# A change to a kernel

A Trainium2 kernel in Tile. Each change is traced through the code before it is run; then its result is given, and at the end why.

## The inputs

From the reference program:

~~~python
D_MODEL = 1024
BATCH = 1
SEQ = 512
DEPTH = 2
MLA_HEADS = 4
MLA_Q_LORA = 384
MLA_KV_LORA = 256
MLA_NOPE_DIM = 128
MLA_ROPE_DIM = 64
MLA_V_DIM = 128
MLA_WIDTH = MLA_HEADS * MLA_V_DIM
ROPE_THETA = 10000.0
Q_BLOCK = 128
MLSTM_HEADS = 4
MLSTM_HEAD_DIM = 64
MLSTM_WIDTH = MLSTM_HEADS * MLSTM_HEAD_DIM
MLSTM_CONV = 5
MLSTM_CHUNK = 64
FNET_GROUPS = 4
FNET_GROUP_DIM = 64
FNET_WIDTH = FNET_GROUPS * FNET_GROUP_DIM
MIX_WIDTH = MLA_WIDTH + MLSTM_WIDTH + FNET_WIDTH
IN_SPLITS = (MLA_Q_LORA, MLA_KV_LORA, MLA_ROPE_DIM, MLSTM_WIDTH, MLSTM_WIDTH, MLSTM_WIDTH, 4 * MLSTM_HEADS, FNET_WIDTH)
D_IN = MLA_Q_LORA + MLA_KV_LORA + MLA_ROPE_DIM + 3 * MLSTM_WIDTH + 4 * MLSTM_HEADS + FNET_WIDTH
D_FF = 2816
PLE_DIM = 256
EPS = 1e-6
kernel_name = 'hybrid_mla_mlstm_fnet_macaron_encoder'
~~~

The reference program's inputs, by name, type and shape:

~~~text
x: float32 [1, 512, 1024]
p: float32 [2, 1, 512, 256]
positions: int32 [1, 512]
ffn1_norm: float32 [2, 1024]
ffn1_w_gate: float32 [2, 1024, 2816]
ffn1_w_up: float32 [2, 1024, 2816]
ffn1_w_down: float32 [2, 2816, 1024]
mix_norm: float32 [2, 1024]
w_in: float32 [2, 1024, 1744]
mla_q_norm: float32 [2, 384]
mla_w_uq: float32 [2, 384, 768]
mla_kv_norm: float32 [2, 256]
mla_w_ukv: float32 [2, 256, 1024]
mlstm_conv_w: float32 [2, 5, 256]
mlstm_conv_b: float32 [2, 256]
mlstm_w_q: float32 [2, 4, 64, 64]
mlstm_w_k: float32 [2, 4, 64, 64]
mlstm_i_bias: float32 [2, 2, 4]
mlstm_f_bias: float32 [2, 2, 4]
mlstm_head_norm: float32 [2, 256]
mlstm_skip: float32 [2, 256]
fnet_w: float32 [2, 4, 64, 64]
fnet_b: float32 [2, 256]
w_out: float32 [2, 1024, 1024]
ffn2_norm: float32 [2, 1024]
ffn2_w_gate: float32 [2, 1024, 2816]
ffn2_w_up: float32 [2, 1024, 2816]
ffn2_w_down: float32 [2, 2816, 1024]
ple_gate_norm: float32 [2, 1024]
ple_w_gate: float32 [2, 1024, 1024]
ple_w_proj: float32 [2, 256, 1024]
ple_post_norm: float32 [2, 1024]
final_norm: float32 [1024]
~~~

## The kernel

This version passes the check below.

~~~python
import math
from contextlib import ExitStack
import numpy as np
import concourse.bass as bass
import concourse.tile as tile
from concourse import mybir
from concourse._compat import with_exitstack
F32 = mybir.dt.float32
F32R = mybir.dt.float32r
I32 = mybir.dt.int32
AF = mybir.ActivationFunctionType
ALU = mybir.AluOpType
AX = mybir.AxisListType
P = 128
L = 2
D = 1024
T = 512
NT = T // P
NK = D // P
DFF = 2816
NF = DFF // P
QL = 384
KVL = 256
NH = 4
PLE = 256
EPS = 1e-6
HALF = T // 2
NB = HALF + 2
CHUNK = 8 * P
MLA_SCALE = (128 + 64) ** -0.5
_G = {}
_off = 0
for _n, _w in (("ffn1", 8), ("mix", 8), ("ffn2", 8), ("pleg", 8), ("post", 8), ("qn", 3), ("kvn", 2),
               ("cw", 10), ("cb", 2), ("hn", 2), ("skip", 2), ("fb", 2), ("ifb", 16)):
    _G[_n] = (_off, _w)
    _off += _w
GW = _off
NG = L * GW + 8
C_ID = 0
C_ID2 = C_ID + P
C_DFT = C_ID2 + 64
C_INV = C_DFT + 2 * P
C_SGN = C_INV + 1
C_N = C_SGN + 1
TWO_PI = 2.0 * math.pi
_c1 = math.floor(TWO_PI * 2 ** 9) / 2 ** 9
_c2 = math.floor((TWO_PI - _c1) * 2 ** 21) / 2 ** 21
_c3 = TWO_PI - _c1 - _c2
CH = {}
_n = 0
def _chunks(name, count):
    global _n
    CH[name] = _n
    _n += count
_chunks("f1gu", 2 * NF)
_chunks("f1d", NF)
_chunks("inN", 3)
_chunks("inT", 10)
_chunks("inF", 2)
_chunks("small", 1)
_chunks("ukvv", 1)
_chunks("uqr", 1)
_chunks("ukq", NH)
_chunks("out", 8)
_chunks("f2gu", 2 * NF)
_chunks("f2d", NF)
_chunks("proj", 2)
_chunks("gate", 8)
NCH = _n
@with_exitstack
def trunk(ctx: ExitStack, tc, xT, pT, pos, W, gains, cst, dftc, out):
    nc = tc.nc
    pools = lambda name, bufs, **kw: ctx.enter_context(tc.tile_pool(name=name, bufs=bufs, **kw))
    cp = pools("cp", 1)
    hp = pools("hp", 1)
    xp = pools("xp", 1)
    wp = pools("wp", 3)
    sp = pools("sp", 2)
    ps = pools("ps", 4, space=bass.MemoryType.PSUM)
    def bank(tag="ps"):
        return ps.tile([P, T], F32, tag=tag, name=tag)
    mm = nc.tensor.matmul
    V, S, G = nc.vector, nc.scalar, nc.gpsimd
    gv = cp.tile([P, NG], F32, name="gv")
    nc.scalar.dma_start(gv, gains)
    cs = cp.tile([P, C_N], F32, name="cs")
    ident = cs[:, C_ID:C_ID + P]
    ones = cp.tile([P, 1], F32, name="ones")
    V.memset(ones, 1.0)
    identr = cp.tile([P, P], F32R, name="identr")
    ident2 = cp.tile([P, 64], F32R, name="ident2")
    mask = cp.tile([P, 2 * P], F32R, name="mask")
    def late_constants():
        S.copy(identr, ident)
        S.copy(ident2, cs[:, C_ID2:C_ID2 + 64])
        m = sp.tile([P, T], F32, tag="sq", name="m", bufs=1)[:, 0:2 * P]
        V.memset(m, 0.0)
        for d in range(2):
            b = m[:, d * P:(d + 1) * P]
            sgn = 1 if d == 0 else -1
            G.affine_select(b, b, pattern=[[sgn, P]], compare_op=ALU.is_ge, fill=-1e30, base=0, channel_multiplier=-sgn)
        S.copy(mask, m)
    def gcol(l, name, i=0):
        o, _ = _G[name]
        c = l * GW + o + i
        return gv[:, c:c + 1]
    def lo_of(lo, x, hi):
        V.tensor_tensor(lo, x, hi.bitcast(F32), op=ALU.subtract)
    def split(hi, lo, x):
        S.copy(hi, x)
        lo_of(lo, x, hi)
    ahead = {}
    def stream(l, c, width=CHUNK):
        if (l, c) in ahead:
            return ahead.pop((l, c))
        raw = wp.tile([P, width], F32, tag="wraw", name="wraw", bufs=3)
        nc.sync.dma_start(raw, W[l, c, :, 0:width])
        hi = wp.tile([P, width], F32R, tag="whi", name="whi")
        lo = wp.tile([P, width], F32R, tag="wlo", name="wlo")
        split(hi, lo, raw)
        return hi, lo
    def mm3(o, wh, wl, xh, xl, first, last):
        mm(o, wh, xh, start=first, stop=False)
        mm(o, wh, xl, start=False, stop=False)
        mm(o, wl, xh, start=False, stop=last)
    def rsqrt(y, v, n):
        s = sp.tile([P, n], I32, tag="rs_i", name="rs_i")
        V.tensor_single_scalar(s, v.bitcast(I32), 1, op=ALU.arith_shift_right)
        g = sp.tile([P, n], I32, tag="rs_g", name="rs_g")
        V.tensor_scalar(g, s, -1.0, 1597463007.0, op0=ALU.mult, op1=ALU.add)
        g = g.bitcast(F32)
        for i in range(3):
            a = sp.tile([P, n], F32, tag="rs_a", name="rs_a")
            V.scalar_tensor_tensor(a, g, -0.5, g, op0=ALU.mult, op1=ALU.mult)
            V.tensor_tensor(a, a, v, op=ALU.mult)
            t = y if i == 2 else sp.tile([P, n], F32, tag="rs_y", name="rs_y")
            V.scalar_tensor_tensor(t, a, 1.5, g, op0=ALU.add, op1=ALU.mult)
            g = t
    class Norm:
        def __init__(self, n):
            self.n, self.acc = n, None
        def add(self, x):
            if self.acc is None:
                self.acc = sp.tile([P, T], F32, tag="sqacc", name="sqacc")
                S.activation(self.acc, x, AF.Square)
            else:
                sq = sp.tile([P, T], F32, tag="sq", name="sq", bufs=1)
                S.activation(sq, x, AF.Square)
                V.tensor_tensor(self.acc, self.acc, sq, op=ALU.add)
        def tok(self):
            pt = bank("pm")
            for c in range(NT):
                mm(pt[:, c:c + 1], self.acc[:, c * P:(c + 1) * P], ones, start=True, stop=True)
            var = sp.tile([P, NT], F32, tag="var", name="var")
            V.tensor_scalar(var, pt[:, 0:NT], 1.0 / self.n, EPS, op0=ALU.mult, op1=ALU.add)
            r = sp.tile([P, NT], F32, tag="rtok", name="rtok", bufs=4)
            rsqrt(r, var, NT)
            return r
        def bc(self, r, scale=1.0):
            pb = bank("pm")
            for c in range(NT):
                mm(pb[:, c * P:(c + 1) * P], r[:, c:c + 1].to_broadcast([P, P]), ident, start=True, stop=True)
            rb = sp.tile([P, T], F32, tag="rbc", name="rbc", bufs=3)
            S.activation(rb, pb, AF.Copy, scale=scale)
            return rb
    cosT = cp.tile([P, T], F32, name="cosT")
    sinT = cp.tile([P, T], F32, name="sinT")
    def rope_tables():
        def tile(tag, dt=F32, bufs=None):
            return sp.tile([P, T], dt, tag=tag, name="rope", bufs=bufs)
        pi = tile("sq", I32, 1)
        nc.scalar.dma_start(pi, pos)
        r = tile("rbc", bufs=3)
        V.tensor_copy(r, pi)
        V.tensor_scalar(r, r, cs[:, C_INV:C_INV + 1], None, op0=ALU.mult)
        k = tile("rbc", bufs=3)
        V.tensor_scalar(k, r, 1.0 / TWO_PI, None, op0=ALU.mult)
        big = 1.5 * 2.0 ** 23
        V.tensor_scalar(k, k, big, None, op0=ALU.add)
        V.tensor_scalar(k, k, -big, None, op0=ALU.add)
        k1 = tile("sqacc")
        big1 = 1.5 * 2.0 ** 34
        V.tensor_scalar(k1, k, big1, None, op0=ALU.add)
        V.tensor_scalar(k1, k1, -big1, None, op0=ALU.add)
        k0 = tile("sqacc")
        V.tensor_tensor(k0, k, k1, op=ALU.subtract)
        for m, cc in ((k1, _c1), (k0, _c1), (k1, _c2), (k0, _c2), (k, _c3)):
            V.scalar_tensor_tensor(r, m, -cc, r, op0=ALU.mult, op1=ALU.add)
        V.tensor_scalar(r, r, math.pi, -math.pi, op0=ALU.min, op1=ALU.max)
        sn = tile("sq", bufs=1)
        S.activation(sn, r, AF.Sin)
        S.activation(r, r, AF.Sin, scale=0.5)
        V.tensor_scalar(sinT, sn, cs[:, C_SGN:C_SGN + 1], None, op0=ALU.mult)
        V.tensor_tensor(r, r, r, op=ALU.mult)
        V.tensor_scalar(cosT, r, -2.0, 1.0, op0=ALU.mult, op1=ALU.add)
    h = hp.tile([P, NK, T], F32, name="h")
    class Stage:
        def __init__(self, g):
            self.g, self.norm = g, Norm(D)
            self.hi, self.lo = [None] * NK, [None] * NK
        def chunk(self, m, norm=True):
            xh = xp.tile([P, T], F32R, tag="xh", name="xh", bufs=NK)
            S.activation(xh, h[:, m], AF.Copy, scale=self.g(m))
            xl = xp.tile([P, T], F32R, tag="xl", name="xl", bufs=NK)
            V.scalar_tensor_tensor(xl, h[:, m], self.g(m), xh.bitcast(F32), op0=ALU.mult, op1=ALU.subtract)
            self.hi[m], self.lo[m] = xh, xl
            if norm:
                self.norm.add(h[:, m])
        def tok(self):
            self.rt = self.norm.tok()
        def bc(self):
            self.rb = self.norm.bc(self.rt)
    def blocks(o, hi, lo, st, base=0):
        for k in range(NK):
            b = slice((base + k) * P, (base + k + 1) * P)
            mm3(o, hi[:, b], lo[:, b], st.hi[k], st.lo[k], k == 0, k == NK - 1)
    def ffn(l, cgu, cd, st, nxt, first=False):
        with tc.tile_pool(name="ap", bufs=2) as ap:
            acts, todo = [], []
            ready = 2 if first else 0
            def gated(pg, pu):
                t = ap.tile([P, T], F32, tag="t", name="t")
                V.tensor_tensor(t, pg, st.rb, op=ALU.mult)
                S.activation(t, t, AF.Silu)
                a = ap.tile([P, T], F32, tag="a", name="a")
                V.tensor_tensor(a, pu, t, op=ALU.mult)
                ah = ap.tile([P, T], F32R, tag="ah", name="ah", bufs=NF)
                al = ap.tile([P, T], F32R, tag="al", name="al", bufs=NF)
                split(ah, al, a)
                acts.append((ah, al))
            for f in range(NF):
                ps2 = []
                for i in range(2):
                    wh, wl = stream(l, cgu + 2 * f + i)
                    ps2.append(bank("pm" if i else "ps"))
                    blocks(ps2[i], wh, wl, st)
                    if 2 * f + i == ready:
                        st.tok()
                    if 2 * f + i == ready + 1:
                        st.bc()
                todo.append(ps2)
                if 2 * f + 1 > ready:
                    for x in todo:
                        gated(*x)
                    todo = []
                if first and f == 3:
                    late_constants()
                    rope_tables()
            cur, at = None, -1
            for m in range(NK):
                py = bank("pm" if m % 2 else "ps")
                for f in range(NF):
                    b = m * NF + f
                    if b // 8 != at:
                        at = b // 8
                        cur = stream(l, cd + at)
                    c = slice((b % 8) * P, (b % 8 + 1) * P)
                    mm3(py, cur[0][:, c], cur[1][:, c], acts[f][0], acts[f][1], f == 0, f == NF - 1)
                y = ap.tile([P, T], F32, tag="t", name="t")
                V.tensor_tensor(y, py, st.rb, op=ALU.mult)
                V.scalar_tensor_tensor(h[:, m], y, 0.5, h[:, m], op0=ALU.mult, op1=ALU.add)
                nxt.chunk(m)
    def mix(l, st, nxt):
        with tc.tile_pool(name="mp", bufs=1) as mp:
            SLOTS = {"t2": 5, "tm": 3, "w1": 6, "sx": 4, "cx": 4, "m": 6, "hs": 2, "lat": 10}
            def t2(name, tag="t2", dt=F32):
                return mp.tile([P, T], dt, tag=tag, name=name, bufs=SLOTS[tag])
            def pair(name, tag):
                return t2(name + "h", tag, F32R), t2(name + "l", tag, F32R)
            def xpair():
                return (xp.tile([P, T], F32R, tag="xh", name="xh", bufs=NK),
                        xp.tile([P, T], F32R, tag="xl", name="xl", bufs=NK))
            def inT(i, tag="ps"):
                wh, wl = stream(l, CH["inT"] + i)
                pt = bank(tag)
                blocks(pt, wh, wl, st)
                return pt
            ys = [None] * NK
            def tokens(first, n, width, after=()):
                per = -(-NK // n)
                pns = [bank() for _ in range(NT)]
                for k in range(NK):
                    if k % per == 0:
                        wh, wl = stream(l, first + k // per, width * min(per, NK - k))
                    b = slice((k % per) * width, (k % per + 1) * width)
                    for c in range(NT):
                        ts = slice(c * P, (c + 1) * P)
                        xh, xl, pn = st.hi[k][:, ts], st.lo[k][:, ts], pns[c][:, 0:width]
                        mm(pn, xh, wh[:, b], start=k == 0, stop=False)
                        mm(pn, xh, wl[:, b], start=False, stop=False)
                        mm(pn, xl, wh[:, b], start=False, stop=k == NK - 1)
                    if k in after:
                        after[k]()
                return pns
            va = mp.tile([P, NT, NH, 65], F32, name="va")
            V.memset(va[:, :, :, 64:65], 1.0)
            g16 = mp.tile([P, NT, 16], F32, name="g16")
            o = l * GW + _G["ifb"][0]
            pns = tokens(CH["inN"], 3, 272, {3: st.tok, 6: st.bc})
            pmx = [inT(j, "pm") for j in range(2)]
            for c in range(NT):
                V.scalar_tensor_tensor(g16[:, c], pns[c][:, 256:272], st.rt[:, c:c + 1], gv[:, o:o + 16],
                                       op0=ALU.mult, op1=ALU.add)
                S.activation(va[:, c, :, 0:64], pns[c][:, 0:256].rearrange("p (h d) -> p h d", d=64), AF.Copy,
                             scale=st.rt[:, c:c + 1])
            plat = [inT(4), inT(5)]
            f8 = g16[:, :, 8:16]
            na = mp.tile([P, NT, 8], F32, name="na")
            V.scalar_tensor_tensor(na, f8, -1.0, f8, op0=ALU.mult, op1=ALU.min)
            S.activation(na, na, AF.Exp)
            S.activation(na, na, AF.Ln, bias=1.0)
            gp = mp.tile([P, NT, 2, 2, 32], F32, name="gp")
            V.memset(gp, 0.0)
            V.tensor_copy(gp[:, :, 0, :, 0:4], g16[:, :, 0:8].rearrange("p c (d h) -> p c d h", d=2))
            for d in range(2):
                V.scalar_tensor_tensor(gp[:, :, 1, d, 0:4], f8[:, :, 4 * d:4 * d + 4], 0.0, na[:, :, 4 * d:4 * d + 4],
                                       op0=ALU.min, op1=ALU.subtract)
            def row(name):
                return t2(name, "w1")[0:64]
            zrow = row("zrow")[:, 0:P]
            V.memset(zrow, 0.0)
            pq = bank("pm")
            for c in range(NT):
                nc.tensor.transpose(pq[:, c * P:(c + 1) * P], gp[:, c].rearrange("p q d h -> p (q d h)"), ident)
            iT, lfT = row("iT"), row("lfT")
            S.copy(iT, pq[0:64])
            S.copy(lfT, pq[64:128])
            mT, bT = row("mT"), row("bT")
            for d in range(2):
                q = slice(32 * d, 32 * d + 32)
                v = slice(None) if d == 0 else slice(None, None, -1)
                V.tensor_tensor_scan(mT[q, v], lfT[q, v], iT[q, v], 0.0, op0=ALU.add, op1=ALU.max)
                for c in range(NT):
                    bc, lc = bT[q, c * P:(c + 1) * P], lfT[q, c * P:(c + 1) * P]
                    V.tensor_tensor_scan(bc[:, v], zrow[q], lc[:, v], 0.0, op0=ALU.add, op1=ALU.add)
            mprev = mp.tile([64, NT], F32, name="mprev")
            V.memset(mprev, 0.0)
            m3 = mT.rearrange("p (c t) -> p c t", t=P)
            b3 = bT.rearrange("p (c t) -> p c t", t=P)
            V.tensor_copy(mprev[0:32, 1:NT], m3[0:32, 0:NT - 1, P - 1])
            V.tensor_copy(mprev[32:64, 0:NT - 1], m3[32:64, 1:NT, 0])
            blm = mp.tile([64, NT], F32, name="blm")
            V.tensor_tensor(blm[0:32], b3[0:32, :, P - 1], m3[0:32, :, P - 1], op=ALU.subtract)
            V.tensor_tensor(blm[32:64], b3[32:64, :, 0], m3[32:64, :, 0], op=ALU.subtract)
            dec = mp.tile([64, NT], F32, name="dec")
            V.tensor_tensor(dec, blm, mprev, op=ALU.add)
            S.activation(dec, dec, AF.Exp)
            qhl = mp.tile([P, T], F32R, name="qhl")
            rhl = mp.tile([P, T], F32R, name="rhl")
            qa, qb = t2("qa"), t2("qb")
            V.tensor_tensor(iT, iT, bT, op=ALU.subtract)
            V.tensor_tensor(bT, bT, mT, op=ALU.subtract)
            for z, d in ((iT, qhl), (bT, rhl)):
                S.copy(d[0:64], z)
                lo_of(d[64:128], z, d[0:64])
            V.tensor_scalar(qb[0:64], mT, -1.0, None, op0=ALU.mult)
            for q, z, w in ((qa, iT, blm), (qb[64:128], bT, mprev)):
                V.tensor_tensor(q[0:64].rearrange("p (c t) -> p c t", t=P), z.rearrange("p (c t) -> p c t", t=P),
                                w.unsqueeze(2).to_broadcast([64, NT, P]), op=ALU.add)
            cols = []
            for n, z in ((1, qa), (2, qb)):
                pq = bank("pm")
                w = 64 * n
                for c in range(NT):
                    nc.tensor.transpose(pq[:, c * w:(c + 1) * w], z[0:w, c * P:(c + 1) * P], ident[0:w, 0:w])
                src = pq[:, 0:NT * w].rearrange("p (c a d h) -> p c a d h", a=n, d=2, h=32)[:, :, :, :, 0:4]
                for a in range(n):
                    dst = mp.tile([P, NT, 2, 4], F32, name="col%d%d" % (n, a))
                    S.activation(dst, src[:, :, a], AF.Exp)
                    cols.append(dst)
            wsN, emN, wstN = cols
            pd = bank("pm")
            for j in range(4):
                for e in range(2):
                    r = 32 * (j // 2) + 2 * (j % 2) + e
                    mm(pd[64 * e:64 * e + 64, 4 * j:4 * j + 4], ident[0:64, r:r + 1].to_broadcast([64, 64]), dec,
                       start=True, stop=True)
            decN = mp.tile([P, 4, NT], F32, name="decN")
            V.tensor_copy(decN, pd[:, 0:16].rearrange("p (j c) -> p j c", c=NT))
            plat += [inT(6), inT(7)]
            xc, xcs, sg = [], [], []
            for j in range(2):
                mx = t2("mx")
                V.tensor_tensor(mx, pmx[j], st.rb, op=ALU.mult)
                acc = t2("cacc")
                V.tensor_scalar(acc, mx, gcol(l, "cw", 2 * 2 + j), None, op0=ALU.mult)
                for i in (0, 1, 3, 4):
                    a, b = max(0, 2 - i), T - max(0, i - 2)
                    V.scalar_tensor_tensor(acc[:, a:b], mx[:, a + i - 2:b + i - 2], gcol(l, "cw", 2 * i + j), acc[:, a:b],
                                           op0=ALU.mult, op1=ALU.add)
                x1 = t2("xc", "sx")
                S.activation(x1, acc, AF.Silu, bias=gcol(l, "cb", j))
                hl = pair("xc", "cx")
                split(hl[0], hl[1], x1)
                V.tensor_scalar(x1, x1, gcol(l, "skip", j), None, op0=ALU.mult)
                xc.append(x1)
                xcs.append(hl)
            swh, swl = stream(l, CH["small"], 768)
            qT, kT, kN = [], [], []
            for j in range(2):
                for i, dst in ((0, qT), (1, kT)):
                    b = slice((2 * i + j) * P, (2 * i + j + 1) * P)
                    pt = bank("pm")
                    mm3(pt, swh[:, b], swl[:, b], xcs[j][0], xcs[j][1], True, True)
                    r = t2("qk", "m")
                    if i == 0:
                        S.activation(r, pt, AF.Copy, scale=0.125)
                    else:
                        S.copy(r, pt)
                    dst.append(r)
                b = slice((2 + j) * P, (3 + j) * P)
                pt = bank("pm")
                for c in range(NT):
                    ts = slice(c * P, (c + 1) * P)
                    mm3(pt[:, ts], xcs[j][0][:, ts], xcs[j][1][:, ts], swh[:, b], swl[:, b], True, True)
                r = t2("kN", "m")
                S.copy(r, pt)
                kN.append(r)
            def latent_in(pts, width):
                nm, fs = Norm(width), []
                for pt in pts:
                    f = t2("lat")
                    V.tensor_tensor(f, pt, st.rb, op=ALU.mult)
                    nm.add(f)
                    fs.append(f)
                return nm, fs
            def latent_out(fs, rb, gname):
                out = []
                for j, f in enumerate(fs):
                    V.scalar_tensor_tensor(f, f, gcol(l, gname, j), rb, op0=ALU.mult, op1=ALU.mult)
                    out.append(pair("lat", "lat"))
                    split(*out[j], f)
                return out
            def rope(src):
                rot = t2("rot")
                for q in range(4):
                    nc.scalar.dma_start(rot[32 * q:32 * q + 32], src[32 * (q ^ 1):32 * (q ^ 1) + 32])
                V.tensor_tensor(src, src, cosT, op=ALU.mult)
                V.tensor_tensor(rot, rot, sinT, op=ALU.mult)
                V.tensor_tensor(src, src, rot, op=ALU.add)
                hl = pair("rope", "w1")
                split(*hl, src)
                return hl
            nk, fk = latent_in(plat[0:2], KVL)
            rk = nk.tok()
            kr = t2("kr")
            V.tensor_tensor(kr, plat[2], st.rb, op=ALU.mult)
            krh, krl = rope(kr)
            ck = latent_out(fk, nk.bc(rk), "kvn")
            Cst = [mp.tile([P, NT, 2, 65], F32, name="cst%d" % j) for j in range(2)]
            for d in range(2):
                order = (0, 1, 2) if d == 0 else (3, 2, 1)
                for j in range(2):
                    kw = t2("kw", "tm").rearrange("p (c h e) -> p c h e", c=NT, h=2)
                    V.tensor_tensor(kw, kN[j].rearrange("p (c h e) -> p c h e", c=NT, h=2),
                                    wsN[:, :, d, 2 * j:2 * j + 2].unsqueeze(3).to_broadcast([P, NT, 2, 64]), op=ALU.mult)
                    pu = bank("pm")
                    for i, c in enumerate(order):
                        for e in range(2):
                            mm(pu[64 * e:64 * e + 64, 65 * i:65 * i + 65], kw[:, c, e], va[:, c, 2 * j + e],
                               start=True, stop=True)
                    step = 1 if d == 0 else -1
                    for i, c in enumerate(order):
                        u = pu[:, 65 * i:65 * i + 65]
                        if i == 0:
                            V.tensor_copy(Cst[j][:, c + step, d], u)
                        else:
                            V.scalar_tensor_tensor(Cst[j][:, c + step, d], Cst[j][:, c, d],
                                                   decN[:, 2 * d + j, c:c + 1], u, op0=ALU.mult, op1=ALU.add)
            hs = [t2("hs", "hs") for _ in range(2)]
            for hd in range(NH):
                j, e = hd // 2, hd % 2
                er = slice(64 * e, 64 * e + 64)
                pS = bank("pm")
                for c in range(NT):
                    ts = slice(c * P, (c + 1) * P)
                    mm(pS[:, ts], kT[j][er, ts], qT[j][er, ts], start=True, stop=True)
                hN = mp.tile([P, 2, NT, 65], F32, tag="hN", name="hN", bufs=2)
                for d in range(2):
                    pr = bank("pm")
                    one = ident2[:, 32 * d + hd:32 * d + hd + 1].to_broadcast([P, P])
                    mm(pr, one, rhl, start=True, stop=False)
                    for c in range(NT):
                        ts = slice(c * P, (c + 1) * P)
                        mm(pr[:, ts], qhl[:, ts], one, start=False, stop=False)
                    mm(pr, identr, mask[:, d * P:(d + 1) * P].unsqueeze(1).to_broadcast([P, NT, P]), start=False, stop=True)
                    E = t2("E", "tm")
                    S.activation(E, pr, AF.Exp)
                    V.tensor_tensor(E, E, pS, op=ALU.mult)
                    po = bank("pm")
                    for c in range(NT):
                        mm(po[:, 65 * c:65 * c + 65], E[:, c * P:(c + 1) * P], va[:, c, hd], start=True, stop=True)
                    cc = (1, 2, 3) if d == 0 else (0, 1, 2)
                    for c in cc:
                        mm(po[:, 260 + 65 * (c - cc[0]):260 + 65 * (c - cc[0]) + 65], qT[j][er, c * P:(c + 1) * P],
                           Cst[j][er, c, d], start=True, stop=True)
                    ti = t2("ti", "tm")[:, 0:195].rearrange("p (c v) -> p c v", v=65)
                    V.tensor_tensor(ti, po[:, 260:455].rearrange("p (c v) -> p c v", v=65),
                                    wstN[:, cc[0]:cc[0] + 3, d, hd].unsqueeze(2).to_broadcast([P, 3, 65]), op=ALU.mult)
                    pi3 = po[:, 0:260].rearrange("p (c v) -> p c v", v=65)
                    V.tensor_tensor(hN[:, d, cc[0]:cc[0] + 3], pi3[:, cc[0]:cc[0] + 3], ti, op=ALU.add)
                    lone = 0 if d == 0 else 3
                    S.copy(hN[:, d, lone], pi3[:, lone])
                den = sp.tile([P, 2, NT], F32, tag="den", name="den")
                V.scalar_tensor_tensor(den, hN[:, :, :, 64], -1.0, hN[:, :, :, 64], op0=ALU.mult, op1=ALU.max)
                V.tensor_tensor(den, den, emN[:, :, :, hd].rearrange("p c d -> p d c"), op=ALU.max)
                V.reciprocal(den, den)
                V.tensor_tensor(hN[:, :, :, 0:64], hN[:, :, :, 0:64], den.unsqueeze(3).to_broadcast([P, 2, NT, 64]),
                                op=ALU.mult)
                V.tensor_tensor(hs[j].rearrange("p (c e d) -> p c e d", c=NT, e=2)[:, :, e], hN[:, 0, :, 0:64],
                                hN[:, 1, :, 0:64], op=ALU.add)
            zs = [pair("z%d" % i, "lat") for i in range(2)]
            wf = [stream(l, CH["inF"] + i) for i in range(2)]
            for c in range(NT):
                pn = bank()
                ts = slice(c * P, (c + 1) * P)
                for k in range(NK):
                    b = slice((k % 4) * 256, (k % 4 + 1) * 256)
                    wh, wl = wf[k // 4]
                    xh, xl = st.hi[k][:, ts], st.lo[k][:, ts]
                    mm(pn[:, 0:256], xh, wh[:, b], start=k == 0, stop=False)
                    mm(pn[:, 0:256], xh, wl[:, b], start=False, stop=False)
                    mm(pn[:, 0:256], xl, wh[:, b], start=False, stop=k == NK - 1)
                zh, zl = (z[:, (c % 2) * 256:(c % 2 + 1) * 256] for z in zs[c // 2])
                S.activation(zh, pn[:, 0:256], AF.Copy, scale=st.rt[:, c:c + 1])
                V.scalar_tensor_tensor(zl, pn[:, 0:256], st.rt[:, c:c + 1], zh.bitcast(F32),
                                       op0=ALU.mult, op1=ALU.subtract)
            dh, dl = [], []
            for i in range(2):
                raw = wp.tile([P, NT * NB], F32, tag="wraw", name="wraw", bufs=3)
                nc.sync.dma_start(raw, dftc[i])
                a = wp.tile([P, NT * NB], F32R, tag="whi", name="whi")
                b = wp.tile([P, NT * NB], F32R, tag="wlo", name="wlo")
                split(a, b, raw)
                dh.append(a)
                dl.append(b)
            fw = mp.tile([P, 2 * P], F32, name="fw")
            nc.sync.dma_start(fw, W[l, CH["small"], :, 512:768])
            pm = bank()
            for j in range(2):
                for i in range(2):
                    b = slice((2 * j + i) * P, (2 * j + i + 1) * P)
                    mm(pm[:, b], cs[:, C_DFT + i * P:C_DFT + (i + 1) * P], fw[:, j * P:(j + 1) * P], start=True, stop=True)
            mh, ml = pair("m", "w1")
            split(mh, ml, pm)
            for j in range(2):
                E2 = []
                for i in range(2):
                    mb = slice((2 * j + i) * P, (2 * j + i + 1) * P)
                    pu = bank()
                    for c in range(NT):
                        b = slice(c * NB, (c + 1) * NB)
                        zb = slice((c % 2) * 256 + j * P, (c % 2) * 256 + (j + 1) * P)
                        zh, zl = zs[c // 2]
                        mm3(pu[:, 0:NB], zh[:, zb], zl[:, zb], dh[i][:, b], dl[i][:, b], c == 0, c == NT - 1)
                    uh, ul = pair("u", "w1")
                    split(uh[:, 0:NB], ul[:, 0:NB], pu[:, 0:NB])
                    pe = bank()
                    mm3(pe[:, 0:NB], mh[:, mb], ml[:, mb], uh[:, 0:NB], ul[:, 0:NB], True, True)
                    E2.append(pe)
                os = t2("os")
                S.copy(os[:, 0:NB], E2[1][:, 0:NB])
                y = t2("yf")
                fb = gcol(l, "fb", j)
                V.scalar_tensor_tensor(y[:, 0:HALF + 1], E2[0][:, 0:HALF + 1], fb, os[:, 0:HALF + 1],
                                       op0=ALU.add, op1=ALU.subtract)
                V.scalar_tensor_tensor(y[:, T - 1:HALF:-1], E2[0][:, 1:HALF], fb, os[:, 1:HALF],
                                       op0=ALU.add, op1=ALU.add)
                ys[6 + j] = pair("y", "cx")
                split(*ys[6 + j], y)
            plat += [inT(8), inT(9)]
            nq, fq = latent_in(plat[3:6], QL)
            po = [inT(2)]
            rq = nq.tok()
            po += [inT(3)]
            for j in range(2):
                s = t2("sg", "sx")
                V.tensor_tensor(s, po[j], st.rb, op=ALU.mult)
                S.activation(s, s, AF.Sigmoid)
                sg.append(s)
            cq = latent_out(fq, nq.bc(rq, MLA_SCALE), "qn")
            for j in range(2):
                h4 = hs[j].rearrange("p (g d) -> p g d", d=64)
                hv = t2("hv", "tm")
                S.activation(hv, hs[j], AF.Square)
                ssq = sp.tile([P, 2 * NT], F32, tag="ssq", name="ssq")
                V.tensor_reduce(ssq, hv.rearrange("p (g d) -> p g d", d=64), axis=AX.X, op=ALU.add)
                V.tensor_scalar(ssq, ssq, 1.0 / 64, EPS, op0=ALU.mult, op1=ALU.add)
                rr = sp.tile([P, 2 * NT], F32, tag="rr", name="rr")
                rsqrt(rr, ssq, 2 * NT)
                V.tensor_tensor(h4, h4, rr.unsqueeze(2).to_broadcast([P, 2 * NT, 64]), op=ALU.mult)
                pt = bank("pm")
                for c in range(NT):
                    nc.tensor.transpose(pt[:, c * P:(c + 1) * P], hs[j][:, c * P:(c + 1) * P], ident)
                y = t2("ym", "tm")
                V.scalar_tensor_tensor(y, pt, gcol(l, "hn", j), xc[j], op0=ALU.mult, op1=ALU.add)
                V.tensor_tensor(y, y, sg[j], op=ALU.mult)
                ys[4 + j] = pair("y", "sx")
                split(*ys[4 + j], y)
            def up(wh, wl, base, src):
                pt = bank()
                for j in range(len(src)):
                    b = slice((base + j) * P, (base + j + 1) * P)
                    mm3(pt, wh[:, b], wl[:, b], src[j][0], src[j][1], j == 0, j == len(src) - 1)
                return pt
            def ups(hd):
                wh, wl = stream(l, CH["ukq"] + hd, 640)
                k, q = xpair(), xpair()
                split(*k, up(wh, wl, 0, ck))
                split(*q, up(wh, wl, 2, cq))
                return k, q
            def rotary():
                wh, wl = stream(l, CH["uqr"], 768)
                for i in range(2):
                    f = t2("f")
                    S.copy(f, up(wh, wl, 3 * i, cq))
                    yield rope(f)
            def values():
                wh, wl = stream(l, CH["ukvv"])
                for c in range(NT):
                    pt = bank()
                    ts = slice(c * P, (c + 1) * P)
                    for j in range(2):
                        b = slice(j * T, (j + 1) * T)
                        mm3(pt, ck[j][0][:, ts], ck[j][1][:, ts], wh[:, b], wl[:, b], j == 0, j == 1)
                    v = xpair()
                    split(*v, pt)
                    yield v
            def scores(hd, k, q):
                (kh, kl), (qh, ql) = k, q
                er = slice(64 * (hd % 2), 64 * (hd % 2) + 64)
                Ps = []
                for c in range(NT):
                    ts = slice(c * P, (c + 1) * P)
                    pS = bank("pm")
                    mm3(pS, qh[:, ts], ql[:, ts], kh, kl, True, False)
                    q2, l2 = (z[er, ts] for z in qr[hd // 2])
                    mm(pS, q2, krh[er], start=False, stop=False)
                    mm(pS, q2, krl[er], start=False, stop=False)
                    mm(pS, l2, krh[er], start=False, stop=True)
                    mx = sp.tile([P, 1], F32, tag="mxs", name="mxs", bufs=4)
                    V.tensor_reduce(mx, pS, axis=AX.X, op=ALU.max, negate=True)
                    pr = t2("prob", "m")
                    sm = sp.tile([P, 1], F32, tag="sms", name="sms", bufs=4)
                    S.activation(pr, pS, AF.Exp, bias=mx, accum_out=sm)
                    V.reciprocal(sm, sm)
                    dg = mp.tile([P, P], F32, tag="dg", name="dg", bufs=NT)
                    V.tensor_scalar(dg, ident, sm, None, op0=ALU.mult)
                    Ps.append((pr, dg))
                return Ps
            def weighted(hd, Ps):
                py = bank()
                for kt in range(NT):
                    pt = bank()
                    for c in range(NT):
                        pr, dg = Ps[c]
                        mm(pt[:, c * P:(c + 1) * P], pr[:, kt * P:(kt + 1) * P], dg, start=True, stop=True)
                    ph, pl = pair("p", "t2")
                    split(ph, pl, pt)
                    b = slice(hd * P, (hd + 1) * P)
                    mm3(py, vs[kt][0][:, b], vs[kt][1][:, b], ph, pl, kt == 0, kt == NT - 1)
                ys[hd] = pair("y", "lat")
                split(*ys[hd], py)
            kq = ups(0)
            qr = list(rotary())
            vs = list(values())
            prev = scores(0, *kq)
            for hd in range(1, NH):
                cur = scores(hd, *ups(hd))
                weighted(hd - 1, prev)
                prev = cur
            weighted(NH - 1, prev)
            for m in range(NK):
                wh, wl = stream(l, CH["out"] + m)
                po = bank("pm" if m % 2 else "ps")
                ks = (6, 7, 4, 5, 0, 1, 2, 3)
                for i, k in enumerate(ks):
                    b = slice(k * P, (k + 1) * P)
                    mm3(po, wh[:, b], wl[:, b], ys[k][0], ys[k][1], i == 0, i == NK - 1)
                V.tensor_tensor(h[:, m], h[:, m], po, op=ALU.add)
                nxt.chunk(m)
    def ple(l, st, nxt):
        with tc.tile_pool(name="pp", bufs=2) as pp:
            raw = wp.tile([P, 2 * T], F32, tag="wraw", name="wraw", bufs=3)
            nc.sync.dma_start(raw, pT[l])
            ph = wp.tile([P, 2 * T], F32R, tag="whi", name="whi")
            pl = wp.tile([P, 2 * T], F32R, tag="wlo", name="wlo")
            split(ph, pl, raw)
            nm = Norm(D)
            es = []
            wj = None
            for m in range(NK):
                if m % 4 == 0:
                    wj = stream(l, CH["proj"] + m // 4)
                pe = bank("pm" if m % 2 else "ps")
                for j in range(2):
                    b = slice((2 * (m % 4) + j) * P, (2 * (m % 4) + j + 1) * P)
                    mm3(pe, wj[0][:, b], wj[1][:, b], ph[:, j * T:(j + 1) * T], pl[:, j * T:(j + 1) * T], j == 0, j == 1)
                if m == 3:
                    st.tok()
                if m == 6:
                    st.bc()
                e = pp.tile([P, T], F32, tag="e", name="e", bufs=NK)
                S.copy(e, pe)
                nm.add(e)
                es.append(e)
            pgs = []
            for m in range(NK):
                gh, gl = stream(l, CH["gate"] + m)
                pgs.append(bank("pm" if m % 2 else "ps"))
                blocks(pgs[m], gh, gl, st)
                if m == 0:
                    r = nm.tok()
                if m == 1:
                    rb = nm.bc(r)
                for i in ((), (0, 1), (m,))[min(m, 2)]:
                    V.scalar_tensor_tensor(es[i], es[i], gcol(l, "post", i), rb, op0=ALU.mult, op1=ALU.mult)
                    t = pp.tile([P, T], F32, tag="t", name="t")
                    V.tensor_tensor(t, pgs[i], st.rb, op=ALU.mult)
                    S.activation(t, t, AF.Sigmoid)
                    V.tensor_tensor(t, t, es[i], op=ALU.mult)
                    V.tensor_tensor(h[:, i], h[:, i], t, op=ALU.add)
                    nxt(i)
    def stage(l, name):
        return Stage(lambda m: gcol(l, name, m))
    st = stage(0, "ffn1")
    for m in range(NK):
        nc.scalar.dma_start(h[:, m], xT[:, m])
        st.chunk(m, norm=False)
        if m in (0, 2, 4):
            c = CH["f1gu"] + m // 2
            ahead[0, c] = stream(0, c)
    nc.scalar.dma_start(cs, cst)
    for m in range(NK):
        st.norm.add(h[:, m])
    for l in range(L):
        s_mix, s_f2, s_pl = stage(l, "mix"), stage(l, "ffn2"), stage(l, "pleg")
        ffn(l, CH["f1gu"], CH["f1d"], st, s_mix, l == 0)
        mix(l, s_mix, s_f2)
        ffn(l, CH["f2gu"], CH["f2d"], s_f2, s_pl)
        if l + 1 < L:
            st = stage(l + 1, "ffn1")
            ple(l, s_pl, st.chunk)
        else:
            nm = Norm(D)
            ple(l, s_pl, lambda m: nm.add(h[:, m]))
            rb = nm.bc(nm.tok())
            for m in range(NK):
                V.scalar_tensor_tensor(h[:, m], h[:, m], gv[:, L * GW + m:L * GW + m + 1], rb, op0=ALU.mult, op1=ALU.mult)
                (nc.sync if m % 2 else nc.scalar).dma_start(out[:, m], h[:, m])
def _lhs(w):
    k, m = w.shape
    return w.reshape(k // P, P, m // P, P).transpose(2, 1, 0, 3).reshape(m // P, P, k)
def _rhs(w):
    k, n = w.shape
    return w.reshape(k // P, P, n).transpose(1, 0, 2).reshape(P, -1)
def _cols(v):
    return v.reshape(-1, P).T
def _pack(a):
    W = np.zeros((L, NCH, P, CHUNK), np.float32)
    gains = np.zeros((P, NG), np.float32)
    for l in range(L):
        def put(name, i, blk):
            W[l, CH[name] + i, :, :blk.shape[1]] = blk
        for n in ("1", "2"):
            g, u = _lhs(a[f"ffn{n}_w_gate"][l]), _lhs(a[f"ffn{n}_w_up"][l])
            for f in range(NF):
                put(f"f{n}gu", 2 * f, g[f])
                put(f"f{n}gu", 2 * f + 1, u[f])
            d = _lhs(a[f"ffn{n}_w_down"][l]).reshape(NK, P, NF, P).transpose(1, 0, 2, 3).reshape(P, NF, CHUNK)
            for f in range(NF):
                put(f"f{n}d", f, d[:, f])
        w = a["w_in"][l]
        o = np.cumsum([0, QL, KVL, 64, 256, 256, 256, 16, 256])
        cq, ckv, kr, mx, mv, mo, mif, fin = (w[:, o[i]:o[i + 1]] for i in range(8))
        r = _rhs(np.concatenate([mv, mif], 1))
        put("inN", 0, r[:, 0:816])
        put("inN", 1, r[:, 816:1632])
        put("inN", 2, r[:, 1632:])
        tiles = _lhs(np.concatenate([mx, mo, ckv, kr, kr, cq], 1))
        for i in range(10):
            put("inT", i, tiles[i])
        r = _rhs(fin)
        put("inF", 0, r[:, :CHUNK])
        put("inF", 1, r[:, CHUNK:])
        w = a["mla_w_uq"][l].reshape(QL, NH, 192)
        w = np.concatenate([w[:, :, 128:].reshape(QL, 256), w[:, :, :128].reshape(QL, 512)], 1)
        t = _lhs(w)
        put("uqr", 0, np.concatenate([t[0], t[1]], 1))
        w = a["mla_w_ukv"][l].reshape(KVL, NH, 256)
        tk = _lhs(w[:, :, :128].reshape(KVL, 512))
        for hd in range(NH):
            put("ukq", hd, np.concatenate([tk[hd], t[2 + hd]], 1))
        put("ukvv", 0, _rhs(w[:, :, 128:].reshape(KVL, 512)))
        for i, n in enumerate(("mlstm_w_q", "mlstm_w_k", "fnet_w")):
            for hd in range(NH):
                e = 64 * (hd % 2)
                c = (2 * i + hd // 2) * P + e
                W[l, CH["small"], e:e + 64, c:c + 64] = a[n][l][hd]
        t = _lhs(a["w_out"][l])
        for m in range(NK):
            put("out", m, t[m])
        t = _lhs(a["ple_w_proj"][l])
        for i in range(2):
            put("proj", i, np.concatenate(list(t[4 * i:4 * i + 4]), 1))
        t = _lhs(a["ple_w_gate"][l])
        for m in range(NK):
            put("gate", m, t[m])
        for n, v in (("ffn1", a["ffn1_norm"][l]), ("mix", a["mix_norm"][l]), ("ffn2", a["ffn2_norm"][l]),
                     ("pleg", a["ple_gate_norm"][l]), ("post", a["ple_post_norm"][l]), ("qn", a["mla_q_norm"][l]),
                     ("kvn", a["mla_kv_norm"][l]), ("cw", a["mlstm_conv_w"][l].reshape(-1)),
                     ("cb", a["mlstm_conv_b"][l]), ("hn", a["mlstm_head_norm"][l]), ("skip", a["mlstm_skip"][l]),
                     ("fb", a["fnet_b"][l])):
            c, w = _G[n]
            gains[:, l * GW + c:l * GW + c + w] = _cols(v)
        c, w = _G["ifb"]
        gains[:, l * GW + c:l * GW + c + w] = np.concatenate(
            [a["mlstm_i_bias"][l].reshape(-1), a["mlstm_f_bias"][l].reshape(-1)])[None]
    gains[:, L * GW:] = _cols(a["final_norm"])
    return W, gains
def _constants():
    cst = np.zeros((P, C_N), np.float64)
    cst[:, C_ID:C_ID + P] = np.eye(P)
    cst[:, C_ID2:C_ID2 + 64] = np.tile(np.eye(64), (2, 1))
    j = np.arange(64)
    a = 2 * np.pi * ((j[:, None] * j[None]) % 64) / 64
    for i, f in enumerate((np.cos(a), np.sin(a))):
        for e in (0, 64):
            cst[e:e + 64, C_DFT + i * P + e:C_DFT + i * P + e + 64] = f / math.sqrt(64 * T)
    inv = np.float32(1.0) / np.power(10000.0, np.arange(0, 64, 2) / 64).astype(np.float32)
    p = np.arange(P)
    cst[:, C_INV] = inv[p % 32]
    cst[:, C_SGN] = np.where(p % 64 < 32, -1, 1)
    t, f = np.arange(T), np.arange(NB)
    a = 2 * np.pi * ((t[:, None] * f[None]) % T) / T
    dft = np.stack([_rhs(np.cos(a)), _rhs(np.sin(a))]).astype(np.float32)
    return cst.astype(np.float32), dft
def kernel(**inputs):
    import concourse.bacc as _bacc
    import concourse.tile as _tile
    from concourse.bass_utils import run_bass_kernel_spmd as _run
    a = {k: np.asarray(v) for k, v in inputs.items()}
    W, gains = _pack(a)
    cst, dft = _constants()
    arrays = {
        "xT": np.ascontiguousarray(a["x"][0].T.reshape(NK, P, T).transpose(1, 0, 2)),
        "pT": np.ascontiguousarray(a["p"][:, 0].transpose(0, 2, 1).reshape(L, 2, P, T).transpose(0, 2, 1, 3)
                                   .reshape(L, P, 2 * T)),
        "pos": np.ascontiguousarray(np.broadcast_to(a["positions"][0][None], (P, T))),
        "W": W, "gains": gains, "cst": cst, "dftc": dft,
    }
    nc = _bacc.Bacc("TRN2", target_bir_lowering=False, num_devices=1)
    args = [nc.dram_tensor(f"in_{n}", v.shape, mybir.dt.from_np(v.dtype), kind="ExternalInput").ap()
            for n, v in arrays.items()]
    args.append(nc.dram_tensor("out_0", (P, NK, T), F32, kind="ExternalOutput").ap())
    with _tile.TileContext(nc) as tc:
        trunk(tc, *args)
    r = _run(nc, [{f"in_{n}": v for n, v in arrays.items()}], core_ids=[0])
    got = np.asarray(r.results[0]["out_0"])
    return np.ascontiguousarray(got.transpose(1, 0, 2).reshape(D, T).T)[None]
~~~

## The check

Each version is built for the chip and then run in the instruction-level simulator with its race detector on. The run must end, and the outputs must be finite and agree with the reference within bounds. A version can fail by a data race, a semaphore race, a deadlock, NaN or inf, wrong values, a read of memory that it has not written, or a refusal by the build. The simulator fills memory that was never written with NaN and refuses most reads of bytes that still belong to an earlier tile. Tile gives a tile its slot at its first write; tiles of one tag take their slots in the order in which the code first writes them, while other ready work may be reordered; a deadlock over slots is found when the kernel is built.

## Change 1, to the kernel above

~~~diff
--- before.py
+++ after.py
@@ -509,7 +509,7 @@
                                 op=ALU.mult)
                 V.tensor_tensor(hs[j].rearrange("p (c e d) -> p c e d", c=NT, e=2)[:, :, e], hN[:, 0, :, 0:64],
                                 hN[:, 1, :, 0:64], op=ALU.add)
-            zs = [pair("z%d" % i, "lat") for i in range(2)]
+            zs = [pair("z%d" % i, "cx") for i in range(2)]
             wf = [stream(l, CH["inF"] + i) for i in range(2)]
             for c in range(NT):
                 pn = bank()
@@ -525,49 +525,6 @@
                 S.activation(zh, pn[:, 0:256], AF.Copy, scale=st.rt[:, c:c + 1])
                 V.scalar_tensor_tensor(zl, pn[:, 0:256], st.rt[:, c:c + 1], zh.bitcast(F32),
                                        op0=ALU.mult, op1=ALU.subtract)
-            dh, dl = [], []
-            for i in range(2):
-                raw = wp.tile([P, NT * NB], F32, tag="wraw", name="wraw", bufs=3)
-                nc.sync.dma_start(raw, dftc[i])
-                a = wp.tile([P, NT * NB], F32R, tag="whi", name="whi")
-                b = wp.tile([P, NT * NB], F32R, tag="wlo", name="wlo")
-                split(a, b, raw)
-                dh.append(a)
-                dl.append(b)
-            fw = mp.tile([P, 2 * P], F32, name="fw")
-            nc.sync.dma_start(fw, W[l, CH["small"], :, 512:768])
-            pm = bank()
-            for j in range(2):
-                for i in range(2):
-                    b = slice((2 * j + i) * P, (2 * j + i + 1) * P)
-                    mm(pm[:, b], cs[:, C_DFT + i * P:C_DFT + (i + 1) * P], fw[:, j * P:(j + 1) * P], start=True, stop=True)
-            mh, ml = pair("m", "w1")
-            split(mh, ml, pm)
-            for j in range(2):
-                E2 = []
-                for i in range(2):
-                    mb = slice((2 * j + i) * P, (2 * j + i + 1) * P)
-                    pu = bank()
-                    for c in range(NT):
-                        b = slice(c * NB, (c + 1) * NB)
-                        zb = slice((c % 2) * 256 + j * P, (c % 2) * 256 + (j + 1) * P)
-                        zh, zl = zs[c // 2]
-                        mm3(pu[:, 0:NB], zh[:, zb], zl[:, zb], dh[i][:, b], dl[i][:, b], c == 0, c == NT - 1)
-                    uh, ul = pair("u", "w1")
-                    split(uh[:, 0:NB], ul[:, 0:NB], pu[:, 0:NB])
-                    pe = bank()
-                    mm3(pe[:, 0:NB], mh[:, mb], ml[:, mb], uh[:, 0:NB], ul[:, 0:NB], True, True)
-                    E2.append(pe)
-                os = t2("os")
-                S.copy(os[:, 0:NB], E2[1][:, 0:NB])
-                y = t2("yf")
-                fb = gcol(l, "fb", j)
-                V.scalar_tensor_tensor(y[:, 0:HALF + 1], E2[0][:, 0:HALF + 1], fb, os[:, 0:HALF + 1],
-                                       op0=ALU.add, op1=ALU.subtract)
-                V.scalar_tensor_tensor(y[:, T - 1:HALF:-1], E2[0][:, 1:HALF], fb, os[:, 1:HALF],
-                                       op0=ALU.add, op1=ALU.add)
-                ys[6 + j] = pair("y", "cx")
-                split(*ys[6 + j], y)
             plat += [inT(8), inT(9)]
             nq, fq = latent_in(plat[3:6], QL)
             po = [inT(2)]
@@ -661,10 +618,58 @@
                     mm3(py, vs[kt][0][:, b], vs[kt][1][:, b], ph, pl, kt == 0, kt == NT - 1)
                 ys[hd] = pair("y", "lat")
                 split(*ys[hd], py)
+            def spectral():
+                dh, dl = [], []
+                for i in range(2):
+                    raw = wp.tile([P, NT * NB], F32, tag="wraw", name="wraw", bufs=3)
+                    nc.sync.dma_start(raw, dftc[i])
+                    a = wp.tile([P, NT * NB], F32R, tag="whi", name="whi")
+                    b = wp.tile([P, NT * NB], F32R, tag="wlo", name="wlo")
+                    split(a, b, raw)
+                    dh.append(a)
+                    dl.append(b)
+                fw = mp.tile([P, 2 * P], F32, name="fw")
+                nc.sync.dma_start(fw, W[l, CH["small"], :, 512:768])
+                pm = bank()
+                for j in range(2):
+                    for i in range(2):
+                        b = slice((2 * j + i) * P, (2 * j + i + 1) * P)
+                        mm(pm[:, b], cs[:, C_DFT + i * P:C_DFT + (i + 1) * P], fw[:, j * P:(j + 1) * P], start=True, stop=True)
+                mh, ml = pair("m", "w1")
+                split(mh, ml, pm)
+                yf = []
+                for j in range(2):
+                    E2 = []
+                    for i in range(2):
+                        mb = slice((2 * j + i) * P, (2 * j + i + 1) * P)
+                        pu = bank()
+                        for c in range(NT):
+                            b = slice(c * NB, (c + 1) * NB)
+                            zb = slice((c % 2) * 256 + j * P, (c % 2) * 256 + (j + 1) * P)
+                            zh, zl = zs[c // 2]
+                            mm3(pu[:, 0:NB], zh[:, zb], zl[:, zb], dh[i][:, b], dl[i][:, b], c == 0, c == NT - 1)
+                        uh, ul = pair("u", "w1")
+                        split(uh[:, 0:NB], ul[:, 0:NB], pu[:, 0:NB])
+                        pe = bank()
+                        mm3(pe[:, 0:NB], mh[:, mb], ml[:, mb], uh[:, 0:NB], ul[:, 0:NB], True, True)
+                        E2.append(pe)
+                    os = t2("os")
+                    S.copy(os[:, 0:NB], E2[1][:, 0:NB])
+                    y = t2("yf")
+                    fb = gcol(l, "fb", j)
+                    V.scalar_tensor_tensor(y[:, 0:HALF + 1], E2[0][:, 0:HALF + 1], fb, os[:, 0:HALF + 1],
+                                           op0=ALU.add, op1=ALU.subtract)
+                    V.scalar_tensor_tensor(y[:, T - 1:HALF:-1], E2[0][:, 1:HALF], fb, os[:, 1:HALF],
+                                           op0=ALU.add, op1=ALU.add)
+                    yf.append(y)
+                for j in range(2):
+                    ys[6 + j] = pair("y", "cx")
+                    split(*ys[6 + j], yf[j])
             kq = ups(0)
             qr = list(rotary())
             vs = list(values())
             prev = scores(0, *kq)
+            spectral()
             for hd in range(1, NH):
                 cur = scores(hd, *ups(hd))
                 weighted(hd - 1, prev)
~~~

### Trace

1. The hunks in order.
- Hunk 1: `zs` pairs move from tag `"lat"` (10 slots) to `"cx"` (4 slots).
- Hunk 2: the inline FNet block (tables `dh`/`dl`, `fw`, `pm`, `mh`/`ml`, `pu`, `uh`/`ul`, `pe`, `os`, `yf`, `ys[6+j]`) is removed from its place before `plat += [inT(8), inT(9)]`.
- Hunk 3: the same block returns as `spectral()`, with both `yf` tiles kept in a list and the `ys[6 + j]` pairs written after the j loop. It is called after `prev = scores(0, *kq)` and before the loop over heads 1 to 3. It touches tags `wraw`, `whi`, `wlo`, `ps`, `w1`, `t2`, `cx` and the tile `fw`.

2. Hunk 1, tag `"cx"`. Its earlier users are the two `hl = pair("xc", "cx")`, which fill 4 slots. Their last reads are the q, k and kN products `mm3(pt, swh..., xcs[j][0], ...)`, all before the mLSTM head loop. Do the four `zs` tiles need a slot still held? No: the later mLSTM code reads `xc[j]` (tag `sx`), not `xcs`. The four `zs` tiles then fill `cx` until the last `mm3(pu[:, 0:NB], zh[:, zb], ...)`.

3. Would the `ys[6 + j] = pair("y", "cx")` tiles wait on `zs` while `zs` waits on them? The old form wrote `ys[6]` inside the j loop, where the j=1 trip still reads `zs`; with `zs` in `cx` that would have been a cycle. The new form writes them after both trips, and `yf` holds the results meanwhile. All four `zs` tiles have been read by then, so this closes.

4. Tag `"lat"`. `t2("lat")` in `latent_in` passes only a name, so those tiles carry tag `t2`. The `lat` tag thus holds `ck` (2 pairs, 4 slots), formerly `zs` (4), `cq` (3 pairs, 6 slots), and `ys[0..3]`. Now `ck` + `cq` = 4 + 6 = 10, exactly full. `ys[0]` in `weighted(0)` must wait until `ups(3)` has read `ck[0]`. That wait follows from live data alone and does not depend on `zs`. While it lasts, `py` of head 0 and then also `py` of head 1 keep one `ps` bank of four each, and the `ups` products can use the others. No new obstacle arises on this tag.

5. Tags `whi` and `wlo`, 3 slots each from `wp = pools("wp", 3)`. `dh` and `dl` take two of each from the tables until the last `pu`, leaving one for `stream` calls. The next writers in code order are those of `ups(1)`. One free slot suffices for it; the stream of `ups(2)` can follow once that one is released. This matters only if `spectral` cannot finish, which steps 6 to 8 examine.

6. Tag `"w1"`, `SLOTS["w1"]` = 6. Its users in code order now:
- five rows `zrow`, `iT`, `lfT`, `mT`, `bT`, dead after the column transposes and scans;
- `krh, krl = rope(kr)`, 2 slots through `pair("rope", "w1")`;
- `qr = list(rotary())`, two trips, each yielding one rope pair: 4 slots;
- in `spectral`, `mh, ml = pair("m", "w1")`, 2 slots, then four `pair("u", "w1")`.

In the old order the `m` and `u` pairs came before `rotary`: `kr` 2 + `m` 2 + `u` 2 = 6, and the `m` and `u` tiles were finished before `qr` took its 4. Does the new order still fit?

7. Who is alive when `spectral` runs? `scores` reads `qr[hd // 2]` and `krh[er]`, `krl[er]`. Pair `qr[0]` is read for hd = 0 and 1; `qr[1]` for hd = 2 and 3; `krh` and `krl` for hd = 0 to 3. After `scores(0)` all six slots are therefore still owed reads: 2 + 4 = 6, none free. `split(mh, ml, pm)` needs two slots, the first of which come free only after `scores(1)` has read `qr[0]`. The first `u` pair needs two further ones while `mh`/`ml` stay live, so it waits for `qr[1]` or `krh`/`krl`, which are released only after `scores(3)`.

8. Could the scheduler run `scores(1)` to `scores(3)` ahead, as ready work, so that the slots come free? `scores(1)` needs `k` and `q` from `ups(1)`, whose `up` does `pt = bank()` on tag `ps`. Tag `ps` tiles in code order from `spectral`: `pm`, then for each (j, i) `pu`, `pe`, and only after them the two banks of `ups(1)`.
- `pm` takes a bank, and its matmuls need only `cs` and `fw`, so it is written; it then waits for `split(mh, ml, pm)`.
- The first `pu` reads `zs` and `dh`, so it can be written too.
- The first `pe` is first written by `mm3(pe[:, 0:NB], mh[:, mb], ml[:, mb], uh[:, 0:NB], ...)`. That needs `mh`, `ml`, `uh`, `ul`, which have no `w1` slot.
- The banks of `ups(1)` stand behind `pe` in the tag's first-write order, so they cannot be written before it.

The circle is: `mh` waits for the release of `qr[0]`, which waits for `scores(1)`, which waits for `k`, `q` of `ups(1)`, which waits for its `ps` bank behind the first `pe`, which waits for `mh`.

9. Does a spare bank break the circle? With `pm` and `pu` holding two of four `ps` banks there may be two free, but first writes of one tag keep code order, so a free bank does not help `ups(1)` to pass `pe`. Even if one passage were granted, the `u` pair needs `scores(3)`, and its `pe` still stands before the banks of `ups(2)` and `ups(3)`. The circle closes a second time.

10. Remaining places. `t2` has 5 slots: the three `fq` tiles end in `latent_out`, `rot` and `f` end in `rope`, and `os`, `yf`, `os`, `yf` fit in five. `fw` is one tile with `bufs=1`, written by its DMA before `mm(pm[:, b], ..., fw[...])`. `ys[6]` and `ys[7]` are written under their names before the `out` loop reads `ks = (6, 7, ...)`. The index arithmetic of `spectral` is identical to the removed block, and `zs`, `st`, `ys` are visible as closure names. No range, operand or engine changes.

11. Weighing. Steps 2, 3, 4 and 10 show no wrong data. Steps 6 to 8 show a demand of two more `w1` slots while all six belong to tiles whose last readers come later in code and depend on `ps` tiles ordered behind `spectral`. It does not depend on timing, so it is met on every schedule and in layer 0 already. The forecast is a slot deadlock over `w1` and `ps`, found when the kernel is built.

Verdict before the run: it deadlocks (chance of passing: 4 in 100).

### Result

The version deadlocked.

~~~text
DeadlockException: Deadlock detected!
Tile whi_4252 (needed by I-4254, InstTensorCopy from kernel.py::110) is waiting for a slot of tag 'whi' (without tag= or offset=, a tile's tag is its name) of pool 'wp' (bufs=3); all of that tag's slots are held by whi_3983, whi_3989, whi_4108.
Tile mh_4000 (needed by I-4002, InstTensorCopy from kernel.py::110) is waiting for a slot of tag 'w1' of pool 'mp' (bufs=6); all of that tag's slots are held by ropeh_3099, ropeh_3843, ropeh_3867, ropel_3100, ropel_3844, ropel_3868.
Tile wraw_4629 (needed by I-4630, InstDMACopy from kernel.py::117) is waiting for a slot of tag 'wraw' (without tag= or offset=, a tile's tag is its name) of pool 'wp' (bufs=3); all of that tag's slots are held by wraw_4250, wraw_4394, wraw_4591.
If the tiles on a line above must be live at the same time, raise bufs= for their tag or give some of them another tag.
  line 861, in kernel: with _tile.TileContext(nc) as tc:
~~~

## Trying a fix

Step 7 found this fault. The message's "w1" line is its count: mh_4000 wants a slot while three ropeh and three ropel tiles, krh/krl and both qr pairs, hold all six. The "whi" and "wraw" lines are streams queued behind it. The m and u pairs must use slots already free at that point.

~~~diff
--- before.py
+++ after.py
@@ -636,5 +636,5 @@
                         b = slice((2 * j + i) * P, (2 * j + i + 1) * P)
                         mm(pm[:, b], cs[:, C_DFT + i * P:C_DFT + (i + 1) * P], fw[:, j * P:(j + 1) * P], start=True, stop=True)
-                mh, ml = pair("m", "w1")
+                mh, ml = pair("m", "hs")
                 split(mh, ml, pm)
                 yf = []
@@ -649,5 +649,5 @@
                             zh, zl = zs[c // 2]
                             mm3(pu[:, 0:NB], zh[:, zb], zl[:, zb], dh[i][:, b], dl[i][:, b], c == 0, c == NT - 1)
-                        uh, ul = pair("u", "w1")
+                        uh, ul = pair("u", "tm")
                         split(uh[:, 0:NB], ul[:, 0:NB], pu[:, 0:NB])
                         pe = bank()
~~~

The two "hs" tiles are last read by the head transposes, and "tm" by the ym products, all before attention, and nothing later uses either tag. So mh/ml fit two slots and each u pair fits three, the next pair waiting only for a pe product. Shapes and slot counts stay, so the space total does too. The remaining risk is a second circle over "ps", "whi" or "lat"; recounting shows spectral() finishing without any later tile, so it weighs little. Chance of passing: 91 in 100.

The patched version passed the check.

The pass confirms that `m` on `hs` and `u` on `tm` break the wait; the patched version was not run on a chip. It cures the fault at an unchanged slot count, adds no needless order and keeps the whole change. The two hunks were not tested apart. One correction: "tm" is not last read "by the ym products" but by `split(*ys[4 + j], y)`, still before attention.

## Why change 1 failed

Tiles of one tag are first written in code order, as the check's description states. The `ps` banks of `ups(1)` therefore stand behind every `pu` and `pe` of `spectral()`, and the readers that would free `w1` stand behind those banks. The message does not name this `ps` link. In the passing kernel the block ran before `rotary()`, so `m` and `u` used the four slots that `qr` took later.

On a chip. The build stops while the instructions are being ordered, so no program exists and nothing reaches a chip.

The trace in hindsight. The forecast was right. One remark of step 3 is false: writing `ys[6]` inside the j loop with `zs` in `cx` would not by itself have been a cycle, since the j=1 products that release `zs` do not need `ys[6]`, and ready work may be reordered past its waiting write. The forecast does not rest on that remark. Steps 7 and 8 decided it and hold. The message also agrees with step 5, in that `whi` is full while another tile waits. The `ps` link of steps 8 and 9 stays an inference from the ordering rule, because no `ps` tile appears in the message. The patched version shows that `zs` on `cx` and the moved `ys[6 + j]` pairs, weighed in steps 2 and 3, do not block the build.

To carry over. When a block is moved later past the creation of long-lived tiles that share its pool tag, recount the tag's slots at the new place, and check whether the readers that would free them need another tag's tiles that are first written after the block's own.
